# A change to a kernel

A Trainium2 kernel in raw Bass. Each change is traced through the code before it is run; then its result is given, and at the end why.

## The inputs

From the reference program:

~~~python
D_MODEL = 1024
BATCH = 1
SEQ = 128
DEPTH = 1
DEC_BATCH = 1
DEC_SEQ = 512
PAST_LEN = 128
GRID_W = 64
RMS_EPS = 1e-6
S5_WIDTH = D_MODEL // 2
S5_GROUP = 16
S5_GROUPS = S5_WIDTH // S5_GROUP
S5_STATE = 64
HG_HEADS = 4
HG_DK = 128
HG_DV = (D_MODEL // 2) // HG_HEADS
HG_WIDTH = HG_HEADS * HG_DV
HG_KW = HG_HEADS * HG_DK
HG_CHUNK = 64
N_EXPERTS = 16
N_GROUPS = 4
EXPERTS_PER_GROUP = N_EXPERTS // N_GROUPS
TOP_K = 2
D_FF = D_MODEL
MOE_BLOCK = 128
IN_COLS = S5_WIDTH + 3 * HG_KW + 2 * HG_WIDTH + 2 * D_MODEL
IN_SPLITS = (S5_WIDTH, S5_WIDTH + HG_KW, S5_WIDTH + 2 * HG_KW, S5_WIDTH + 3 * HG_KW,
             S5_WIDTH + 3 * HG_KW + HG_WIDTH, S5_WIDTH + 3 * HG_KW + 2 * HG_WIDTH,
             S5_WIDTH + 3 * HG_KW + 2 * HG_WIDTH + D_MODEL)
kernel_name = 'hybrid_s5_hgrn2_moe_diffusion_step'
~~~

The reference program's inputs, by name, type and shape:

~~~text
x_prompt: float32 [1, 128, 1024]
x_sample: float32 [1, 512, 1024]
state_s5_re: float32 [1, 1, 2, 32, 64]
state_s5_im: float32 [1, 1, 2, 32, 64]
state_hg: float32 [1, 1, 2, 4, 128, 128]
c: float32 [1, 1024]
c_ctx: float32 [1024]
w_ada: float32 [1, 1024, 6144]
b_ada: float32 [1, 6144]
norm1_w: float32 [1, 1024]
norm2_w: float32 [1, 1024]
w_in: float32 [1, 1024, 5120]
s5_lam_re: float32 [1, 2, 32, 64]
s5_lam_im: float32 [1, 2, 32, 64]
s5_log_step: float32 [1, 2, 32]
s5_b_re: float32 [1, 32, 64, 16]
s5_b_im: float32 [1, 32, 64, 16]
s5_c_re: float32 [1, 32, 16, 64]
s5_c_im: float32 [1, 32, 16, 64]
s5_d: float32 [1, 32, 16]
s5_w_glu: float32 [1, 512, 512]
s5_b_glu: float32 [1, 512]
hg_lb_logits: float32 [1, 2, 512]
hg_norm_w: float32 [1, 512]
w_br_s5: float32 [1, 512, 1024]
w_br_hg: float32 [1, 512, 1024]
w_out: float32 [1, 1024, 1024]
router_w: float32 [1024, 16]
router_b: float32 [16]
moe_w_gate: float32 [1, 16, 1024, 1024]
moe_w_up: float32 [1, 16, 1024, 1024]
moe_w_down: float32 [1, 16, 1024, 1024]
norm_f_w: float32 [1024]
~~~

## The kernel

This version passes the check below. Parts that the changes do not touch are left out, as marked.

~~~python
import itertools
import numpy as np
import concourse.bass as bass
from concourse import mybir
from contextlib import ExitStack
F32 = mybir.dt.float32
I32 = mybir.dt.int32
U8 = mybir.dt.uint8
ALU = mybir.AluOpType
ACT = mybir.ActivationFunctionType
AX = mybir.AxisListType
P = 128
D = 1024
KD = D // P
SAMPLE = 512
PROMPT = 128
TOK = SAMPLE + PROMPT
HALF = TOK // 2
CH = TOK // P
SCH = SAMPLE // P
EPS = 1e-6
BLK = 8
NB = TOK // BLK
SB = SAMPLE // BLK
PB = PROMPT // BLK
GROUPS, STATE, GC = 32, 64, 16
PAIRS = GROUPS // 2
SLOT = 2 * 2 * PAIRS
KW = (2 * BLK - 1) * GC
TWO_PI = 6.283185307179586
MAGIC = 12582912.0
HEADS = 4
LEVELS = 7
SMALL_LEVELS = 5
TILE = 32
EXPERTS, EGROUPS, EPG = 16, 4, 4
MB = 64
OVER = (2 * TOK - EXPERTS) // MB
NBLK = EXPERTS + OVER
X_ROWS = (NBLK + 2) * MB
# ... lines 41 to 47 stand in the diff
T_G = (54, 59, 64, 69)
TILES = T_MERGE + 3 * KD
RING = 6
GRP = 4
ADA_LATER = 8
K_STEP = 10
SMALL = {}
_at = 0
for _name, _n in (("lam_re", 32), ("lam_im", 32), ("log_step", 32), ("b_re", 256), ("b_im", 256), ("c_re", 256),
                  ("c_im", 256), ("h0", 64), ("cvec", 16), ("b_ada", 48), ("norm1", 8), ("norm2", 8),
                  ("lb_logits", 8), ("hg_norm", 4), ("b_glu", 4), ("s5_d", 8), ("router_b", 16),
                  ("pos_row", 32), ("pos_col", 256), ("id16", 16), ("count", 64)):
    SMALL[_name] = (_at, _n)
    _at += _n
SMALL_COLS = _at
CONST = {"ident": (0, 128), "ones": (128, 128), "before": (256, 128), "lower": (384, 16), "eps": (400, 1),
         "select": (402, 2), "ident32": (404, 32)}
CONST_COLS = 448
def hybrid_step(nc, x_t, x_rows, pos_rows, small, const, masks, stream, w_out, norm_f, hg_state, router_w,
                w_gate, w_up, w_down, y_rows, s5_new, hg_new):
    ctx = ExitStack()
    with ctx:
        def sem(name):
            return ctx.enter_context(nc.semaphore(name))
        base = nc.sbuf_base
        base = (base + 63) // 64 * 64
        def at(name, offset, shape, dt=F32):
            return nc.alloc_sbuf_tensor_at(name, shape, dt, offset=base + offset)
        top = [0]
        def put(name, shape, dt=F32):
            size = 4 if dt != U8 else 1
            for n in shape[1:]:
                size *= n
            here = top[0]
            top[0] = (here + size + 63) // 64 * 64
            return at(name, here, shape, dt)
        sm = put("small_params", [P, SMALL_COLS])
        cst = put("constants", [P, CONST_COLS])
        mask = put("masks", [P, SMALL_LEVELS, TILE], U8)
        mod = put("mod", [P, 48, 2])
        csil = put("c_silu", [P, KD, 32])
        scale1 = put("norm_scale1", [P, KD, 2])
        scale2 = put("norm_scale2", [P, KD, 2])
        lb = put("lower_bound", [P, 8])
        lb1 = put("one_minus_lb", [P, 8])
        dec = put("chunk_decay", [P, 2, HEADS, CH])
        gone = top[0]
        pw = put("powers", [P, BLK + 1, 2, 32])
        pwr = put("powers_reversed", [P, BLK + 1, 2, 32])
        bbar = put("b_bar", [P, 2, 2, PAIRS * GC + GC])
        arep = put("decay_re", [P, SLOT])
        aimp = put("decay_im", [P, SLOT])
        lt = put("lam_tmp", [P, 12, 32])
        sc1 = put("scan_tmp1", [P, 2, SLOT])
        sc2 = put("scan_tmp2", [P, 2, SLOT])
        dmat = put("skip_diag", [P, 8, GC])
        small_end = top[0]
        h_t = put("h_t", [P, KD, TOK])
        ring0 = top[0]
        ring = put("weight_ring", [P, RING, KD, P])
        qs0 = top[0]
        q = put("q", [P, HEADS, TOK])
        ff0 = top[0]
        ff = put("f_fwd", [P, HEADS, TOK])
        fb = put("f_bwd", [P, HEADS, TOK])
        v = put("v", [P, CH, 512])
        pool0 = top[0]
        m_lhs = put("m_lhs", [P, 2, 2, PAIRS, BLK + 1, GC])
# ... lines 116 to 123 left out
        end = top[0]
        top[0] = end + 2048
# ... lines 126 to 129 left out
        assert base + end <= nc.sbuf_usable_end, (base + end, nc.sbuf_usable_end)
        x_tt = at("x_t_sb", ff0, [P, KD, TOK])
        x_sq = at("x_squared", uf0, [P, KD, TOK])
        mask_f = at("masks_f32", ff0 + 20480, [P, SMALL_LEVELS, TILE])
        rms = at("rms", qs0, [P, 2, HALF])
        u_perm = at("u_permuted", uf0, [P, 4, BLK, NB])
        gpre = [at("g_pre0", w0, [P, 2, PAIRS, BLK, GC]), at("g_pre1", ff0, [P, 2, PAIRS, BLK, GC])]
        gt = [at("g_lhs0", w0, [P, 2, PAIRS, P]), at("g_lhs1", ff0, [P, 2, PAIRS, P])]
        kc = at("kernels", tmp0, [P, 8, KW])
        yg = at("s5_out", tmp0, [P, GROUPS, NB])
        g_t = at("gelu_t", gone, [P, 4, TOK])
        ys0 = end - 4 * TOK * 4
        y_s5 = at("y_s5", ys0, [P, 4, TOK])
        qd = [at("q_fwd", pool0, [P, HEADS, TOK]), at("q_bwd", pool0 + 10240, [P, HEADS, TOK])]
        kd = [at("k_fwd", pool0 + 20480, [P, HEADS, TOK]), at("k_bwd", pool0 + 30720, [P, HEADS, TOK])]
        k_sum = at("k_sum", ys0, [P, HEADS, TOK])
        k_both = [at("k_both0", pool0 + 40960, [P, HEADS, TOK]), at("k_both1", pool0 + 61440, [P, HEADS, TOK])]
        q_both = [at("q_both0", pool0 + 51200, [P, HEADS, TOK]), at("q_both1", pool0 + 71680, [P, HEADS, TOK])]
        att = at("att", pool0 + 40960, [P, CH, HEADS, P])
        kd_t = at("kd_t", pool0 + 51200, [P, 4, HEADS, P])
        st = at("hg_states", pool0 + 61440, [P, 2, CH, HEADS, P])
        assert pool0 + 61440 + 20480 <= ys0
        g_hg = at("g_out", qs0, [P, HEADS, TOK])
        o_sq = at("o_squared", pool0 + 30720, [P, 2, HEADS, P])
        orms = at("o_rms", pool0 + 34816, [P, 2, HEADS, P])
        o_sb = at("o_sb", pool0 + 38912, [P, HEADS, P])
        y_hg = at("y_hg", pool0 + 20480, [P, HEADS, TOK])
        merged = at("merged", qs0, [P, KD, TOK])
        gates = at("gates", qs0 + 20480, [P, 2, 2, 2, HALF])
        mtmp = at("merge_tmp", qs0 + 30720, [P, 2, HALF])
        diag = at("row_diag", qs0 + 33280, [P, 2, 512])
        a2_row = at("scale2_row", pool0, [P, 2, D])
        b2_row = at("shift2_row", pool0 + 8192, [P, 2, D])
        wo = at("w_out_sb", pool0 + 30720, [P, KD, D])
        xp = at("x_and_pos", pool0 + 63488, [P, 2, 2, D])
        x2 = at("x2", small_end, [P, CH, D])
        g2_row = at("gate2_row", ring0, [P, 2, D])
        nf_row = at("norm_f_row", ring0 + 8192, [P, D])
        g1_row = at("gate1_row", gone, [P, 2, D])
        h2 = at("h2", qs0 + 20480, [P, CH, D])
        h2_t = [at(f"h2_t{c}", ring0 + 12288 + 4096 * c if c < 3 else pool0 + 16384 + 4096 * (c - 3), [P, KD, P])
                for c in range(CH)]
        zero = at("zero", end, [P, 512])
        pick = at("last_tokens", ring0 + 17408, [P, 2, CH, 2, MB])
        pick0 = at("first_tokens", ring0 + 22528, [P, CH, MB])
        pick_t = at("last_tokens_t", qs0, [P, 2, CH, P])
        ada_rows = at("ada_rows", end, [P, GRP * P])
        assert base + end + 2048 <= nc.sbuf_usable_end
        ada_rows1 = [at(f"ada_rows1_{i}", pool0 + 2048 * i, [P, GRP * P]) for i in range(4)]
        ada_rows2 = [ada_rows, ada_rows_b]
        rt = at("router_tiles", gone, [P, 24, CH * EXPERTS])
        rcmp = at("router_compare", gone + 24 * 320, [P, 2, CH * EXPERTS * EPG])
        rint = at("router_ints", gone + 24 * 320 + 2560, [P, 80], I32)
        rw_scaled = at("router_w_scaled", end + 4096, [P, 2, KD, 32])
        rw_shift = at("router_w_shift", end + 6144, [P, KD, 2, EXPERTS])
        rbias = at("router_bias", end + 7168, [P, 2, EXPERTS])
        raw = at("router_raw", end + 7296, [P, CH, EXPERTS])
        part = at("router_parts", end + 7616, [P, 2, P])
        assert end + 7616 + 1024 <= top[0]
        rms2 = at("row_rms", gone + 24 * 320 + 2560 + 320, [P, 8 * CH])
        rw = at("router_w_sb", gone + 24 * 320 + 2560 + 512, [P, KD, EXPERTS])
        assert gone + 24 * 320 + 2560 + 512 + 512 <= small_end
        w_slot = [at(f"expert_w{s}", end - s * 4096, [P, KD, P]) for s in range(3 * KF)]
        x_blk = at("x_block", qs0, [P, D])
        x_blk_t = at("x_block_t", qs0 + 4096, [P, KD, MB])
        act_t = at("act_t", qs0 + 6144, [P, KF, MB])
        y_blk = at("y_block", qs0 + 8192, [P, 512])
        silu = at("silu_tmp", qs0 + 10240, [P, 2, MB])
# ... lines 198 to 205 stand in the diff
        ps = ctx.enter_context(nc.psum_tensor("ps", [P, 8, 512], F32))
        def pair(job):
            n = job % 3
            return ps[:, 2 * n:2 * n + 2, 0:HALF]
        def pair_flat(job):
            n = job % 3
            return ps[:, 2 * n:2 * n + 2, :]
        def bank(job):
            return ps[:, 6 + job % 2, :]
        u_dram = nc.dram_tensor("u_scratch", [4, P, BLK, NB], F32, kind="Internal").ap()
        g_dram = nc.dram_tensor("g_scratch", [GROUPS, GC, BLK, NB], F32, kind="Internal").ap()
        x_sorted = nc.dram_tensor("x_sorted", [X_ROWS, D], F32, kind="Internal").ap()
        y_sorted = nc.dram_tensor("y_sorted", [Y_ROWS, D], F32, kind="Internal").ap()
        small_in = sem("small_in")
        x_in = sem("x_in")
        const_in = sem("const_in")
        masks_in = sem("masks_in")
        tile_in = [sem(f"tile_in{s}") for s in range(RING)]
        tile_used = sem("tile_used")
        y_hg_ready = sem("y_hg_ready")
        wo_in = sem("wo_in")
        hg_out = sem("hg_out")
        xp_in = [sem(f"xp_in{s}") for s in range(2)]
        norm_f_in = sem("norm_f_in")
        x2_ready = sem("x2_ready")
        h2_ready = sem("h2_ready")
        x_scattered = sem("x_scattered")
        gu_in = [sem(f"gu_in{s}") for s in range(KF)]
        dn_in = [sem(f"dn_in{s}") for s in range(KF)]
        stage_in = [sem(f"stage_in{s}") for s in range(STAGED)]
        stage_full = sem("stage_full")
        slot_free = sem("slot_free")
        slot_filled = sem("slot_filled")
        gate_free = sem("gate_free")
        route_ready = sem("route_ready")
        gu_done = sem("gu_done")
        down_done = sem("down_done")
        fin_ready = sem("fin_ready")
        out_done = sem("out_done")
        s5_out = sem("s5_out")
        pool_step = sem("pool_step")
        mask_ready = sem("mask_ready")
        act_took = sem("act_took")
        u_stored = sem("u_stored")
        u_loaded = sem("u_loaded")
        zeroed = sem("zeroed")
        for_act = sem("for_act")
        m_ready = sem("m_ready")
        kc_ready = sem("kc_ready")
        w_loaded = sem("w_loaded")
        scan_done = sem("scan_done")
        g_stored = sem("g_stored")
        g_loaded = sem("g_loaded")
        y_s5_ready = sem("y_s5_ready")
        hg0_in = sem("hg0_in")
        states_ready = sem("states_ready")
        rw_in = sem("rw_in")
        rw_ready = sem("rw_ready")
        raw_logit = sem("raw_logit")
        x_blk_in = sem("x_blk_in")
        y_copied = sem("y_copied")
        xt_done = sem("xt_done")
        y_stored = sem("y_stored")
        y_zeroed = sem("y_zeroed")
        blocks_done = sem("blocks_done")
        got_in = [sem(f"got_in{s}") for s in range(CH)]
        pick_ready = sem("pick_ready")
# ... lines 273 to 328 left out
        def par(name):
            a, m = SMALL[name]
            return sm[:, a:a + m]
# ... lines 332 to 372 left out
        TILE_CHUNKS = ((0, 3), (3, CH))
        HALF_CHUNKS = ((0, 2), (2, 4), (4, CH))
        KV_CHUNKS = ((0, 1, 2, SCH), (3, 2, 1, SCH))
        RAW1 = (A["ada1a"], A["ada1a"] + 1, A["ada1b"], A["ada1b"] + 1)
        block = ctx.enter_context(nc.Block())
        @block.sync
        def _(sp):
            sp.dma_start(sm[:, :], small).then_inc(small_in, 16)
            sp.dma_start(x_tt[:, :, :], x_t).then_inc(x_in, 16)
            for s in range(RING):
                sp.dma_start(ring[:, s, :, :], stream[s, :, :, :]).then_inc(tile_in[s], 16)
                if s == 1:
                    sp.dma_start(cst[:, :], const).then_inc(const_in, 16)
            with sp.Fori(1, TILES // RING) as i:
                for s in range(RING):
                    sp.wait_ge(tile_used, i * RING + (s - RING + 1))
                    sp.dma_start(ring[:, s, :, :], stream[bass.ds(i * RING + s, 1), :, :, :]
                                 .rearrange("a p k c -> p (a k) c")).then_inc(tile_in[s], 16)
            for t in range(TILES // RING * RING, TILES):
                sp.wait_ge(tile_used, t - RING + 1)
                sp.dma_start(ring[:, t % RING, :, :], stream[t, :, :, :]).then_inc(tile_in[t % RING], 16)
            sp.wait_ge(y_hg_ready, CH)
            sp.dma_start(wo[:, :, :], w_out).then_inc(wo_in, 16)
            sp.wait_ge(hg_out, 32)
            for c in range(2):
                sp.dma_start(xp[:, c, 0, :], x_rows[c, :, :]).then_inc(xp_in[c], 16)
                sp.dma_start(xp[:, c, 1, :], pos_rows[c, :, :]).then_inc(xp_in[c], 16)
            sp.wait_ge(tile_used, TILES)
            sp.dma_start(nf_row[:, :], norm_f[0:1, :].partition_broadcast(P)).then_inc(norm_f_in, 16)
            def first_expert(slots):
                for n in slots:
                    f, kind = n // 3, n % 3
                    sp.dma_start(w_slot[n][:, :, :], (w_gate, w_up, w_down)[kind][0, f, :, :, :])\
                        .then_inc(dn_in[f] if kind == 2 else gu_in[f], 16)
            sp.wait_ge(zeroed, ZEROED)
            sp.wait_ge(y_zeroed, 32)
            first_expert(range(0, 4))
            for c in range(2, CH):
                sp.wait_ge(x2_ready, c - 1)
                sp.dma_start(xp[:, c % 2, 0, :], x_rows[c, :, :]).then_inc(xp_in[c % 2], 16)
                if c < SCH:
                    sp.dma_start(xp[:, c % 2, 1, :], pos_rows[c, :, :]).then_inc(xp_in[c % 2], 16)
            sp.wait_ge(for_dve, wo_job("W41") + 1)
            first_expert(range(9, 18))
            sp.wait_ge(x2_ready, CH)
            first_expert(range(4, 9))
            sp.wait_ge(h2_ready, CH)
            first_expert(range(21, 24))
            sp.wait_ge(act_took, h2_job("L", CH - 1) + 1)
            first_expert(range(18, 21))
            sp.wait_ge(x_scattered, 16 * 2 * CH)
            sp.dma_start(x_blk[0:MB, :], x_sorted[MB:2 * MB, :]).then_inc(x_blk_in, 16)
            sp.wait_ge(route_ready, 1)
            sp.wait_ge(xt_done, 1)
            def next_expert(n, staged):
                b = sp.value_load(rint[0:1, bass.ds(n + START, 1)], min_val=0, max_val=NBLK)
                e = sp.value_load(rint[0:1, bass.ds(n + EXPERT, 1)], min_val=0, max_val=EXPERTS - 1)
                for s in range(staged):
                    sp.wait_ge(slot_filled, n * STAGED + (s + 1 - STAGED))
                    sp.dma_start(stage[s], (w_gate, w_up)[s % 2][bass.ds(e, 1), s // 2, :, :, :]
                                 .rearrange("a p k c -> p (a k c)")).then_inc(stage_in[s], 16)
                sp.wait_ge(gu_done, b * KF + (staged // 2 + 1))
                sp.sem_inc(gate_free, 1)
                for f in range(staged // 2, KF):
                    if f > staged // 2:
                        sp.wait_ge(gu_done, b * KF + (f + 1))
                    sp.dma_start(w_slot[3 * f][:, :, :], w_gate[bass.ds(e, 1), f, :, :, :]
# ... lines 440 to 445 stand in the diff
                                 .rearrange("a p k c -> p (a k) c")).then_inc(dn_in[f], 16)
            with sp.Fori(1, EXPERTS - 1) as n:
# ... lines 448 to 456 stand in the diff
            sp.wait_ge(out_done, 16 * CH)
            sp.wait_ge(s5_out, 16)
        def dest(c, j):
            return rint[:, DEST + CH * j + c:DEST + 1 + CH * j + c]
        def toeplitz(eng, which, loaded):
            for s in which:
                lo = (BLK - 1 - s) * GC
                for r in range(4):
                    eng.dma_start(wt[s * GC:(s + 1) * GC, r, :, :],
                                  kc[r * 32:r * 32 + GC, :, lo:lo + P]).then_inc(loaded, 16)
        @block.gpsimd
        def _(pool):
            steps = [0]
            def done(ins):
                steps[0] += 1
                ins.then_inc(pool_step, 1)
                pool.wait_ge(pool_step, steps[0])
            pool.wait_ge(masks_in, 16)
            nc.gpsimd.tensor_copy(mask[:, :, :], mask_f[:, :, :]).then_inc(mask_ready, 1)
            pool.wait_ge(mask_ready, 1)
            pool.wait_ge(act_took, A["u"] + 4)
            pool.dma_start(u_dram.rearrange("m p s b -> p m (s b)"),
                           u_perm[:, :, :, :].rearrange("p m s b -> p m (s b)")).then_inc(u_stored, 16)
            pool.wait_ge(u_stored, 16)
            u_src = u_dram.rearrange("m p s b -> (m p) s b").rearrange("(g c) s b -> s c g b", c=GC)
            for s in range(BLK):
                pool.dma_start(uf[s * GC:(s + 1) * GC, :, :], u_src[s, :, :, :]).then_inc(u_loaded, 16)
            done(nc.gpsimd.memset(zero[:, :], 0.0))
            for r in range(0, X_ROWS, P):
                n = min(P, X_ROWS - r)
                pool.dma_start(x_sorted[r:r + n, :].rearrange("r (h d) -> r h d", h=2), bc(zero[0:n, :], 1, 2))\
                    .then_inc(zeroed, 16)
            for r in range(Y_ZERO, Y_ROWS, P):
                n = min(P, Y_ROWS - r)
                pool.dma_start(y_sorted[r:r + n, :].rearrange("r (h d) -> r h d", h=2), bc(zero[0:n, :], 1, 2))\
                    .then_inc(zeroed if r < Y_ROWS - 2 * P else y_zeroed, 16)
            pool.wait_ge(zeroed, ZEROED)
            pool.wait_ge(y_zeroed, 32)
            pool.wait_ge(kc_ready, 1)
            toeplitz(pool, range(BLK), w_loaded)
            pool.wait_ge(scan_done, 1)
            pool.dma_start(s5_new, xh[:, NB, :]).then_inc(s5_out, 16)
            for n in range(4):
                pool.wait_ge(act_took, mid_job("Y", n) + 1)
                g_dst = g_dram[8 * n:8 * n + 8, :, :, :].rearrange("g c t b -> t c g b")
                for t8 in range(BLK):
                    pool.dma_start(g_dst[t8, :, :, :], yg[t8 * GC:(t8 + 1) * GC, 8 * n:8 * n + 8, :])\
                        .then_inc(g_stored, 16)
                pool.wait_ge(g_stored, 16 * BLK * (n + 1))
                pool.dma_start(g_t[:, n, :], g_dram[8 * n:8 * n + 8, :, :, :].rearrange("g c t b -> (g c) (t b)"))\
                    .then_inc(g_loaded, 16)
            pool.wait_ge(for_dve, att_job("N31") + 1)
            pool.dma_start(st[:, 0, 0, :, :], hg_state[0, :, :, :].rearrange("h d v -> d h v")).then_inc(hg0_in, 16)
            pool.dma_start(st[:, 1, SCH - 1, :, :], hg_state[1, :, :, :].rearrange("h d v -> d h v"))\
                .then_inc(hg0_in, 16)
            pool.wait_ge(states_ready, 1)
            for d in range(2):
                pool.dma_start(hg_new[d, :, :, :].rearrange("h d v -> d h v"), st[:, d, SCH, :, :])\
                    .then_inc(hg_out, 16)
            pool.dma_start(rw[:, :, :], router_w).then_inc(rw_in, 16)
            pool.wait_ge(zeroed, ZEROED)
            pool.wait_ge(dest_ready, 1)
            pool.wait_ge(h2_ready, CH)
            for c in range(CH):
                for j in range(2):
                    pool.indirect_dma_start(out=x_sorted, out_offset=bass.IndirectOffsetOnAxis(ap=dest(c, j), axis=0),
                                            in_=h2[:, c, :], in_offset=None).then_inc(x_scattered, 16)
            pool.wait_ge(route_ready, 1)
            pool.sem_inc(y_copied, 1)
            for f in range(STAGED // 2):
                pool.wait_ge(gu_in[f], 32)
                pool.sem_inc(slot_filled, 2)
            with pool.Fori(1, EXPERTS - 1) as n:
                b = pool.value_load(rint[0:1, bass.ds(n + START, 1)], min_val=0, max_val=NBLK)
                for s in range(STAGED):
                    f = s // 2
                    pool.wait_ge(stage_in[s], n * 16)
                    pool.sem_inc(stage_full, 1)
                    if s % 2 == 0:
                        pool.wait_ge(gu_done, b * KF + (f + 1))
                        pool.sem_inc(slot_free, 1)
                    nc.gpsimd.tensor_copy(w_slot[3 * f + s % 2][:, :, :].rearrange("p k c -> p (k c)"), stage[s])\
                        .then_inc(slot_filled, 1)
            stored = pool.value_load(rint[0:1, LAST2:LAST2 + 1], min_val=EXPERTS - 2, max_val=NBLK - 2)
            pool.wait_ge(y_stored, stored * 32 + 32)
            pool.sem_inc(blocks_done, 1)
            pool.wait_ge(blocks_done, 1)
            for c in range(CH):
                if c >= 2:
                    pool.wait_ge(got_used, c - 1)
                for j in range(2):
                    pool.indirect_dma_start(out=got[2 * (c % 2) + j], out_offset=None, in_=y_sorted,
                                            in_offset=bass.IndirectOffsetOnAxis(ap=dest(c, j), axis=0))\
                        .then_inc(got_in[c], 16)
        @block.scalar
        def _(act):
            eps = con("eps")
            act.wait_ge(small_in, 16)
            act.wait_ge(c_zeroed, 1)
            nc.scalar.activation(csil[:, :, 0:2], par("cvec").rearrange("p (k v) -> p k v", v=2), ACT.Silu)\
                .then_inc(c_ready, 1)
            nc.scalar.activation(lt[:, 2, :], par("log_step"), ACT.Exp).then_inc(step_ready, 1)
            act.wait_ge(lb_sub, 1)
            nc.scalar.activation(lb[:, :], lb[:, :], ACT.Exp).then_inc(lb_exp, 1)
            def take(job, out, func, src=None, **kw):
                act.wait_ge(for_act, job + 1)
                nc.scalar.activation(out, pair(job) if src is None else src, func, **kw).then_inc(act_took, 1)
            def take_rows(job, out, count):
                take(job, out[:, 0:count * P], ACT.Copy, pair_flat(job)[:, 0, 0:count * P])
            act.wait_ge(x_ready, 1)
            nc.scalar.activation(x_sq[:, :, :], x_tt[:, :, :], ACT.Square).then_inc(sq_ready, 1)
            take_rows(RAW1[0], ada_rows1[0], GRP)
            act.wait_ge(angle_ready, 1)
            nc.scalar.activation(lt[:, 3, :], lt[:, 8, :], ACT.Exp)
            nc.scalar.activation(lt[:, 6, :], lt[:, 4, :], ACT.Sin)
            nc.scalar.activation(lt[:, 7, :], lt[:, 4, :], ACT.Sin, scale=0.5).then_inc(sin_ready, 1)
            take_rows(RAW1[1], ada_rows1[1], GRP)
            act.wait_ge(const_in, 16)
            act.wait_ge(for_act, A["ss1"] + 1)
            nc.scalar.activation(rms[:, :, :], pair(A["ss1"]), ACT.Ln, scale=1.0 / D, bias=eps).then_inc(rms_log, 1)
            act.wait_ge(rms_log, 1)
            nc.scalar.activation(rms[:, :, :], rms[:, :, :], ACT.Exp, scale=-0.5).then_inc(rms_ready, 1)
            act.wait_ge(rms_ready, 1)
            act.sem_inc(act_took, 1)
            take_rows(RAW1[2], ada_rows1[2], GRP)
            take_rows(RAW1[3], ada_rows1[3], GRP)
            for k in range(KD):
                act.wait_ge(xs_ready, k + 1)
                for cv, (lo, hi) in enumerate(((0, SAMPLE), (SAMPLE, TOK))):
                    last = nc.scalar.activation(h_t[:, k, lo:hi], x_tt[:, k, lo:hi], ACT.Identity,
                                                bias=mod[:, k, cv:cv + 1])
                last.then_inc(h_ready, 1)
            act.dma_start(mask_f[:, :, :], masks).then_inc(masks_in, 16)
            def halves(ap):
                return ap.rearrange("p (a t) -> p a t", a=2)
            for m in range(4):
                act.wait_ge(for_act, A["u"] + m + 1)
                for a in range(2):
                    last = nc.scalar.activation(u_perm[:, m, :, a * (NB // 2):(a + 1) * (NB // 2)],
                                                pair(A["u"] + m)[:, a, :].rearrange("p (b s) -> p s b", s=BLK), ACT.Copy)
                last.then_inc(act_took, 1)
            act.wait_ge(mask_ready, 1)
            for c in range(CH):
                take(A["v"] + c, v[:, c, :], ACT.Copy, pair_flat(A["v"] + c)[:, 0, :])
            for n in range(8):
                d, ri, half = n // 4, n // 2 % 2, n % 2
                job = A["gt"] + n
                take(job, gt[d][:, ri, 8 * half:8 * half + 8, :].rearrange("p (a i) c -> p a (i c)", a=2), ACT.Copy,
                     pair_flat(job))
            for n in range(8):
                d, ri, half = n // 4, n // 2 % 2, n % 2
                job = A["x"] + n
                c0 = d * 32 + ri * PAIRS + 8 * half
                src = pair(job).rearrange("p a (i b) -> p a i b", b=NB)
                act.wait_ge(for_act, job + 1)
                one = src[:, :, :, 0:SB - 1] if d == 0 else src[:, :, :, SB - 1:0:-1]
                two = src[:, :, :, SB:NB] if d == 0 else src[:, :, :, NB - 1:SB - 1:-1]
# ... lines 614 to 726 left out
            def square2(c):
# ... lines 728 to 731 left out
                nc.scalar.activation(rms2[:, 8 + c:9 + c], rms2[:, c:c + 1], ACT.Sqrt, scale=1.0 / D, bias=eps)\
# ... lines 733 to 769 left out
            act.sem_inc(y_stored, 32)
# ... lines 771 to 803 left out
            for c in range(CH):
# ... lines 805 to 808 left out
                nc.scalar.activation(rms2[:, 24 + c:25 + c], rms2[:, 16 + c:17 + c], ACT.Sqrt, scale=1.0 / D, bias=eps)\
                    .then_inc(fss_ready, 1)
        @block.vector
        def _(dve):
            steps = [0]
            vec = nc.vector
            def note(ins):
                steps[0] += 1
                ins.then_inc(dve_step, 1)
            def settle():
                dve.wait_ge(dve_step, steps[0])
            def done(ins):
                note(ins)
                settle()
# ... lines 823 to 1048 left out
            def take_diagonal():
                for a, (c0, c1) in enumerate(TILE_CHUNKS):
                    job = att_job(f"D{a}")
                    n = (c1 - c0) * HEADS
                    dve.wait_ge(for_dve, job + 1)
                    took(vec.scalar_tensor_tensor(att_d[:, c0:c1, :, :].rearrange("p c h t -> p (c h) t"),
                                                  compact(job, c1 - c0), float(P) ** -0.5, bc(con("ident32"), 1, n),
# ... lines 1056 to 1107 left out
            for m in range(HEADS):
                dve.wait_ge(act_took, q_job(m) + 1)
                for d in range(2):
                    last = vec.scalar_tensor_tensor(qd[d][:, m, :], q[:, m, :], float(P) ** -0.5, (ff, fb)[d][:, m, :],
# ... lines 1112 to 1244 left out
                    scale_logit(2)
                    scale_logit(3)
                norm2(c)
            scale_logit(CH - 1)
            vec.nop().then_inc(raw_logit, 1)
            def tile3(n, m=EXPERTS):
                return rt[:, n, 0:CH * m].rearrange("p (c e) -> p c e", c=CH)
            N_SC, N_SEL, N_RANK, N_GS, N_GR, N_M, N_W, N_D5, N_POS, N_CAR, N_CNT, N_OV, N_INC, N_OB, N_START, \
                N_AFTER, N_ROW, N_T1, N_T2, N_A, N_B = range(21)
            cmp1 = rcmp[:, 0, :].rearrange("p (g j k) -> p g j k", j=EPG, k=EPG)
            cmp2 = rcmp[:, 1, :].rearrange("p (g j k) -> p g j k", j=EPG, k=EPG)
            lower = con("lower").rearrange("p (j k) -> p j k", j=EPG)
            def ranks(out, vals, groups):
                other = vals.unsqueeze(2).broadcast_to((P, groups, EPG, EPG))
                own = vals.unsqueeze(3).broadcast_to((P, groups, EPG, EPG))
                c1, c2 = cmp1[:, 0:groups, :, :], cmp2[:, 0:groups, :, :]
                note(vec.tensor_tensor(c1, other, own, ALU.is_gt))
                done(vec.tensor_tensor(c2, other, own, ALU.is_equal))
                done(vec.tensor_tensor(c2, c2, bc(lower, 1, groups), ALU.mult))
                done(vec.tensor_tensor(c1, c1, c2, ALU.add))
                done(vec.tensor_reduce(out, c1, AX.X, ALU.add))
            dve.wait_ge(logit_in, 1)
            done(vec.tensor_tensor(tile3(N_SEL), tile3(N_SC), bc(par("router_b"), 1, CH), ALU.add))
            sel = rt[:, N_SEL, :].rearrange("p (g j) -> p g j", j=EPG)
            ranks(rt[:, N_RANK, :].rearrange("p (g j) -> p g j", j=EPG), sel, CH * EGROUPS)
            done(vec.tensor_scalar(rt[:, N_RANK, :], rt[:, N_RANK, :], 1.5, None, ALU.is_lt))
            done(vec.tensor_tensor(rt[:, N_T1, :], rt[:, N_SEL, :], rt[:, N_RANK, :], ALU.mult))
            done(vec.tensor_reduce(rt[:, N_GS, 0:20], rt[:, N_T1, :].rearrange("p (g j) -> p g j", j=EPG), AX.X, ALU.add))
            ranks(rt[:, N_GR, 0:20].rearrange("p (g j) -> p g j", j=EGROUPS),
                  rt[:, N_GS, 0:20].rearrange("p (g j) -> p g j", j=EGROUPS), CH)
            done(vec.tensor_scalar(rt[:, N_GR, 0:20], rt[:, N_GR, 0:20], 0.5, None, ALU.is_lt))
            vec.tensor_tensor(rt[:, N_M, :].rearrange("p (g j) -> p g j", j=EPG),
                              rt[:, N_RANK, :].rearrange("p (g j) -> p g j", j=EPG), bc(rt[:, N_GR, 0:20], 2, EPG),
                              ALU.mult).then_inc(sel_ready, 1)
            dve.wait_ge(sel_ready, 1)
            done(vec.tensor_tensor(rt[:, N_W, :], rt[:, N_SC, :], rt[:, N_M, :], ALU.mult))
            done(vec.tensor_reduce(rt[:, N_D5, 0:5], tile3(N_W), AX.X, ALU.add))
            done(vec.reciprocal(rt[:, N_D5, 0:5], rt[:, N_D5, 0:5]))
            done(vec.tensor_tensor(tile3(N_W), tile3(N_W), bc(rt[:, N_D5, 0:5], 2, EXPERTS), ALU.mult))
            job = V["prefix"]
            dve.wait_ge(for_dve, job + 1)
            pre = bank(job)
            note(vec.tensor_copy(rt[:, N_T2, :], pre[:, 80:160]))
            took(vec.tensor_copy(rt[:, N_POS, :], pre[:, 0:80]), job)
            settle()
            for c in range(1, CH):
                if c == 1:
                    done(vec.tensor_copy(tile3(N_CAR)[:, 1, :], tile3(N_T2)[:, 0, :]))
                else:
                    done(vec.tensor_tensor(tile3(N_CAR)[:, c, :], tile3(N_CAR)[:, c - 1, :], tile3(N_T2)[:, c - 1, :],
                                           ALU.add))
            note(vec.tensor_tensor(rt[:, N_CNT, 0:16], tile3(N_CAR)[:, CH - 1, :], tile3(N_T2)[:, CH - 1, :], ALU.add))
            done(vec.tensor_tensor(tile3(N_POS)[:, 1:, :], tile3(N_POS)[:, 1:, :], tile3(N_CAR)[:, 1:, :], ALU.add))
            note(vec.tensor_tensor(pick0[:, :, :], bc(par("count")[:, 0:MB], 1, CH), bc(tile3(N_POS)[:, :, 0], 2, MB),
                                   ALU.is_equal))
            settle()
            vec.tensor_tensor(pick0[:, :, :], pick0[:, :, :], bc(tile3(N_M)[:, :, 0], 2, MB), ALU.mult)\
                .then_inc(pick0_ready, 1)
            cnt, ov, inc, ob, start, after = (rt[:, n, 0:16] for n in (N_CNT, N_OV, N_INC, N_OB, N_START, N_AFTER))
            more = TOK // MB - 1
            over = rcmp[:, 0, 0:EXPERTS * more].rearrange("p (e j) -> p e j", e=EXPERTS)
            done(vec.tensor_scalar(ov, cnt, 1.0 / MB, None, ALU.mult))
            done(vec.tensor_tensor(over, bc(ov, 2, more), bc(par("count")[:, 1:1 + more], 1, EXPERTS), ALU.is_gt))
            done(vec.tensor_reduce(ov, over, AX.X, ALU.add))
            place, key, turn = (rt[:, N_GR, 20 + 16 * j:36 + 16 * j] for j in range(3))
            ids = par("count")[:, 0:EXPERTS]
            sq1, sq2 = (rcmp[:, j, 0:EXPERTS * EXPERTS].rearrange("p (e o) -> p e o", e=EXPERTS) for j in range(2))
            done(vec.scalar_tensor_tensor(key, cnt, float(EXPERTS), ids, ALU.mult, ALU.add))
# ... lines 1313 to 1322 stand in the diff
            done(vec.tensor_tensor(start, ob, place, ALU.add))
            note(vec.scalar_tensor_tensor(after, start, 1.0, ov, ALU.add, ALU.add))
            done(vec.scalar_tensor_tensor(tile3(N_ROW), bc(start, 1, CH), float(MB), tile3(N_POS), ALU.mult, ALU.add))
            big = float(1 << 20)
            done(vec.tensor_scalar(rt[:, N_T1, :], rt[:, N_M, :], -big, big, ALU.mult, ALU.add))
            note(vec.tensor_tensor(rt[:, N_A, :], rt[:, N_ROW, :], rt[:, N_T1, :], ALU.add))
            done(vec.tensor_tensor(rt[:, N_B, :], rt[:, N_ROW, :], rt[:, N_M, :], ALU.mult))
            note(vec.tensor_reduce(rt[:, N_D5, 0:5], tile3(N_A), AX.X, ALU.min))
            done(vec.tensor_reduce(rt[:, N_D5, 5:10], tile3(N_B), AX.X, ALU.max))
            for j, n in enumerate((N_A, N_B)):
                done(vec.tensor_tensor(tile3(n), tile3(n), bc(rt[:, N_D5, 5 * j:5 * j + 5], 2, EXPERTS), ALU.is_equal))
                done(vec.tensor_tensor(rt[:, n, :], rt[:, n, :], rt[:, N_W, :], ALU.mult))
                done(vec.tensor_reduce(rt[:, N_GS, 20 + 5 * j:25 + 5 * j], tile3(n), AX.X, ALU.add))
            vec.tensor_copy(rint[:, DEST:DEST + 2 * CH], rt[:, N_D5, 0:10]).then_inc(dest_ready, 1)
            own = bc(par("count")[:, 0:NBLK], 2, EXPERTS)
            r1 = rcmp[:, :, :].rearrange("p a n -> p (a n)")[:, 0:NBLK * EXPERTS].rearrange("p (j e) -> p j e", j=NBLK)
            done(vec.tensor_tensor(r1, own, bc(after, 1, NBLK), ALU.is_ge))
            done(vec.tensor_reduce(rt[:, N_T1, 0:NBLK], r1, AX.X, ALU.add))
            note(vec.tensor_copy(rint[:, 0:NBLK], rt[:, N_T1, 0:NBLK]))
            done(vec.tensor_tensor(sq2, bc(ids, 2, EXPERTS), bc(place, 1, EXPERTS), ALU.is_equal))
            done(vec.tensor_tensor(sq1, sq2, bc(start, 1, EXPERTS), ALU.mult))
            note(vec.tensor_reduce(turn, sq1, AX.X, ALU.add))
            done(vec.tensor_tensor(sq2, sq2, bc(ids, 1, EXPERTS), ALU.mult))
            done(vec.tensor_reduce(key, sq2, AX.X, ALU.add))
            done(vec.tensor_reduce(ob[:, 0:1], after, AX.X, ALU.max))
            note(vec.tensor_copy(rint[:, TOTAL:TOTAL + 1], ob[:, 0:1]))
            note(vec.tensor_copy(rint[:, EXPERT:EXPERT + EXPERTS], key))
            done(vec.tensor_scalar(rint[:, START:START + EXPERTS], turn, -1.0, None, ALU.add))
            note(vec.tensor_scalar(rint[:, LAST2:LAST2 + 1], ob[:, 0:1], -2.0, None, ALU.add))
            done(vec.tensor_scalar(rt[:, N_D5, 10:11], ob[:, 0:1], float(-MB), float(2 * MB), ALU.mult, ALU.add))
            vec.nop().then_inc(route_ready, 1)
            slots = bc(par("count")[:, 0:MB], 1, CH)
            hit1, hit2 = (rcmp[:, j, :].rearrange("p (c t) -> p c t", c=CH) for j in range(2))
            def last_places():
                done(vec.tensor_tensor(rt[:, N_A, 0:10], rt[:, N_D5, 0:10],
                                       rt[:, N_D5, 10:11].broadcast_to((P, 10)), ALU.add))
                note(vec.tensor_scalar(rt[:, N_A, 10:20], rt[:, N_A, 0:10], float(-MB), None, ALU.add))
            def last_hits(u):
                settle()
                note(vec.tensor_tensor(hit1, slots, bc(rt[:, N_A, 10 * u:10 * u + 5], 2, MB), ALU.is_equal))
                done(vec.tensor_tensor(hit2, slots, bc(rt[:, N_A, 10 * u + 5:10 * u + 10], 2, MB), ALU.is_equal))
                note(vec.tensor_tensor(hit1, hit1, bc(rt[:, N_GS, 20:25], 2, MB), ALU.mult))
                note(vec.tensor_tensor(hit2, hit2, bc(rt[:, N_GS, 25:30], 2, MB), ALU.mult))
            def last_pick(u):
                settle()
                note(vec.tensor_tensor(pick[:, u, :, 0, :], hit1, hit2, ALU.add))
                note(vec.tensor_tensor(pick[:, u, :, 1, :], hit1, hit2, ALU.add))
            last2 = dve.value_load(rint[0:1, LAST2:LAST2 + 1], min_val=EXPERTS - 2, max_val=NBLK - 2)
            def add_gathered(n):
                c, part = n // 4, n % 4
                cv = 0 if c < SCH else 1
                j = part % 2
                row = got[2 * (c % 2) + j]
                if part == 0:
                    dve.wait_ge(got_in[c], 32)
                if part < 2:
                    note(vec.scalar_tensor_tensor(row, row, rt[:, N_GS, 20 + 5 * j + c:21 + 5 * j + c],
                                                  g2_row[:, cv, :], ALU.mult, ALU.mult))
                    return
                settle()
                note(vec.tensor_tensor(x2[:, c, :], x2[:, c, :], row, ALU.add))
                if part == 3:
                    settle()
                    vec.nop().then_inc(got_used, 1)
            def take_last(u, cv):
                for half in range(2):
                    rows = slice(MB * half, MB * half + MB)
                    last = vec.tensor_tensor(y_last[rows, u, cv, :], ps[rows, 4, :],
# ... lines 1391 to 1446 left out
        def _(pe):
# ... lines 1448 to 1731 left out
            tile_products("D", k_sum, q)
# ... lines 1733 to 1896 left out
            with pe.Fori(0, NBLK) as i:
                with pe.If(i < blocks):
# ... lines 1899 to 1910 left out
                    for f in range(KF):
                        if f < STAGED // 2:
                            pe.wait_ge(slot_filled, e * STAGED + (2 * f + 2))
                        else:
                            pe.wait_ge(gu_in[f], e * 32 + 32)
# ... lines 1916 to 1939 left out
            def add_last(c, u):
                cv = 0 if c < SCH else 1
                pe.wait_ge(y_last_ready, 2 * u + cv + 1)
                for half in range(2):
                    rows = slice(MB * half, MB * half + MB)
                    last = mm(ps[:, 2 * (c % 2) + half, :], pick_t[rows, u, c, :], y_last[rows, u, cv, :],
# ... lines 1946 to 1974 left out
def _positions():
    quarter = D // 4
# ... lines 1977 to 1984 left out
def kernel(**inputs):
# ... lines 1986 to 1997 left out
        at, n = SMALL[name]
# ... lines 1999 to 2036 left out
    ins = {
        "x_t": x_all.T.reshape(KD, P, TOK).transpose(1, 0, 2),
        "x_rows": x_all.reshape(CH, P, D),
        "pos_rows": full.reshape(SCH, P, D),
# ... lines 2041 to 2044 left out
        "w_out": a["w_out"][0].reshape(KD, P, D).transpose(1, 0, 2),
        "norm_f": a["norm_f_w"].reshape(1, D),
# ... lines 2047 to 2052 left out
    outs = {"y_rows": (CH, P, D), "s5_new": (P, SLOT), "hg_new": (2, HEADS, P, P)}
# ... lines 2054 to 2063 left out
    y = np.asarray(r.results[0]["out_y_rows"]).reshape(TOK, D)
# ... lines 2065 to 2068 left out
~~~

## The check

Each version is built for the chip and then run in the instruction-level simulator with its race detector on. The run must end, and the outputs must be finite and agree with the reference within bounds. A version can fail by a data race, a semaphore race, a deadlock, NaN or inf, wrong values, a read of memory that it has not written, or a refusal by the build. The simulator fills memory that was never written with NaN and refuses most reads of bytes that still belong to an earlier tile. The race detector takes semaphore waits and drains, with what follows from them, as order. Queue order serves between TensorE's matmuls and transposes, except in the row-tile case below; on another engine it does not order a compute instruction's write after an earlier compute instruction's read, whatever the distance. It also counts as data races, when nothing orders them, two engines on one PSUM bank and 32-partition quadrant, reads included; two matmuls from different row tiles of one tiling mode into one bank and quadrant; and two Pool instructions in which different Q7 cores both read or both write the same 16 partitions, the cores being counted from each operand's start partition. A wait on an engine's compute instruction covers its earlier compute instructions. Most reads of SBUF or PSUM bytes last written under another tensor's name are refused, padding included.

## Change 1, to the kernel above

~~~diff
--- before.py
+++ after.py
@@ -41,7 +41,7 @@
 Y_ROWS = NBLK * MB
 DFF = 1024
 KF = DFF // P
-STAGED = 8
+STAGED = 10
 T_ADA1, T_U, T_V, T_FF, T_FB, T_Q, T_MERGE = 0, 16, 20, 24, 28, 32, 74
 T_ADA2 = (36, 41, 46, 50, 55, 60, 65, 70)
 T_GLU = (40, 45)
@@ -198,8 +198,9 @@
         y_last = at("y_last", qs0 + 10752, [P, 2, 2, 512])
         got = [at(f"gathered{i}", qs0 + 20480 + i * 4096, [P, D])[:, :] for i in range(4)]
         b_at = SMALL["b_re"][0]
-        stage = got + [at("staged0", qs0 + 36864, [P, D])[:, :], at("staged1", end + 4096, [P, D])[:, :], sm[:, b_at:b_at + D],
-                 at("staged3", ring0 + 12288, [P, D])[:, :]]
+        y_last_rows = y_last[:, :, :, :].rearrange("p u v n -> p (u v n)")
+        stage = [at("staged0", end + 4096, [P, D])[:, :], sm[:, b_at:b_at + D], at("staged2", ring0 + 12288, [P, D])[:, :],
+                 y_last_rows[:, 0:D], y_last_rows[:, D:2 * D], at("staged5", qs0 + 36864, [P, D])[:, :]] + got
         assert end + 8192 <= top[0] and len(stage) == STAGED and qs0 + 40960 <= end - 23 * 4096
         fin = [at(f"final{i}", pool0 + (10 + i) * 4096, [P, D]) for i in range(CH)]
         fsq = at("final_sq", pool0 + 15 * 4096, [P, D])
@@ -440,6 +441,10 @@
                                  .rearrange("a p k c -> p (a k) c")).then_inc(gu_in[f], 16)
                     sp.dma_start(w_slot[3 * f + 1][:, :, :], w_up[bass.ds(e, 1), f, :, :, :]
                                  .rearrange("a p k c -> p (a k) c")).then_inc(gu_in[f], 16)
+                if staged == 0:
+                    for f in range(STAGED // 2):
+                        sp.wait_ge(gu_in[f], 64)
+                        sp.sem_inc(slot_filled, 2)
                 for f in range(KF):
                     sp.wait_ge(down_done, b * KF + (f + 1))
                     sp.dma_start(w_slot[3 * f + 2][:, :, :], w_down[bass.ds(e, 1), f, :, :, :]
@@ -448,9 +453,6 @@
                 next_expert(n, STAGED)
             with sp.Fori(EXPERTS - 1, EXPERTS) as n:
                 next_expert(n, 0)
-            for f in range(STAGED // 2):
-                sp.wait_ge(gu_in[f], 64)
-                sp.sem_inc(slot_filled, 2)
             for c in range(CH):
                 sp.wait_ge(fin_ready, c + 1)
                 sp.dma_start(y_rows[c, :, :], fin[c][:, :]).then_inc(out_done, 16)
@@ -1313,10 +1315,9 @@
             done(vec.memset(key[:, 0:1], -1.0))
             done(vec.tensor_tensor(sq1, bc(key, 2, EXPERTS), bc(key, 1, EXPERTS), ALU.is_gt))
             done(vec.tensor_reduce(place, sq1, AX.X, ALU.add))
-            note(vec.tensor_scalar(turn, place, -2.0, float(2 * EXPERTS), ALU.mult, ALU.add))
-            done(vec.tensor_scalar(place, place, 2.0, -1.0, ALU.mult, ALU.add))
+            note(vec.tensor_scalar(turn, place, -2.0, float(2 * EXPERTS - 1), ALU.mult, ALU.add))
+            done(vec.tensor_scalar(place, place, 2.0, None, ALU.mult))
             done(vec.tensor_tensor(place, place, turn, ALU.min))
-            done(vec.tensor_scalar(place, place, 0.0, None, ALU.max))
             done(vec.tensor_tensor(sq1, bc(place, 2, EXPERTS), bc(place, 1, EXPERTS), ALU.is_gt))
             done(vec.tensor_tensor(sq1, sq1, bc(ov, 1, EXPERTS), ALU.mult))
             done(vec.tensor_reduce(ob, sq1, AX.X, ALU.add))
~~~

### Trace

1. The hunks.
- Hunk 1: `STAGED` 8 to 10; touches `stage_in`, the `slot_filled` counts, loops over `STAGED // 2` (4 to 5).
- Hunk 2: `stage` reordered and grown to ten; two entries are views of `y_last`; `got` moves to `stage[6..9]`.
- Hunks 3 and 4: the `gu_in >= 64` / `slot_filled += 2` block moves inside `next_expert`, before the `down_done` loop, for `staged == 0`.
- Hunk 5: the formula for `place` and `turn`; the `max` with 0 goes.

2. Hunk 5. `sq1[e,o] = key[e] > key[o]`, so the rank r counts smaller keys. Expert 0 has key -1, so r = 0. Keys `cnt*16 + id` are distinct. Old place: max(0, min(2r-1, 32-2r)). New: min(2r, 31-2r). r = 0..7 gives 0, 2, .., 14 (r=7: min(14,17)). r = 8 gives min(16,15) = 15, r = 9 gives 13, r = 15 gives 1. This is a permutation of 0..15 with expert 0 at place 0, as `first_expert` and `pick0` need; nothing is negative. The `note` on `turn` and the in-place `done` on `place` are neighbours as before: the new multiply writes `place` after an unsettled read, but the old line had that same shape with the same operands, and only constants differ. The removed `done` carried only its own settle; the `min` before it still settles. The last place now goes to r = 8 instead of the old one (2r-1 = 15 also at r = 8), so it is the same expert.

3. Counts of `slot_filled`. Pool first adds 2 for f = 0..4: 10. For n = 1 SP waits `n*10 + s + 1 - 10` = 1..10, met by those. Pool's copies for n bring the value from 10n to 10n+10. SP at n = 2, s = 0 waits 11: the copy out of `stage[0]` for n = 1, so the reload follows the read. PE waits `e*10 + 2f + 2` for f < 5: e = 1, f = 4 gives 20, the last copy of n = 1. After n = 14 the value is 150. PE at e = 15 waits 152..160, supplied by SP. The counts agree.

4. `gu_in`. For f < 5: 32 from `first_expert`, none in staged trips, 32 from the last expert: 64, as waited. For f >= 5: 32 a trip, so `e*32 + 32` holds. f = 4 changes class on SP, Pool and PE alike, all through `STAGED // 2`.

5. The moved block. Does SP's +2 race with Pool's increments? At n = 15 SP waits `gu_done >= b*8 + f + 1` for every f up to 7 before the block. START holds `turn - 1`, the block before the expert's first, so this is the last block of place 14, whose gate and up products waited for `slot_filled` up to 150. Pool's increments are all behind, and SP's follow in steps of 2.
Deadlock? SP now waits on its own DMAs (`gu_in[f] >= 64`), already issued, before the `down_done` loop. Nothing there depends on PE. The `w_down` loads for the last expert are issued slightly later but are still issued. No cycle.
Register use: the block sits in `Fori(15, 16)`, constants only.

6. New addresses. `y_last` is `[P,2,2,512]` fp32, 8192 bytes at qs0+10752..18944. `silu` ends at 10240+512 = 10752; `got[0]` starts at 20480. The views `0:D` and `D:2D` are 4096 bytes each, contiguous, under the name `y_last`, so no foreign-name read arises: DMA writes, Pool reads the same name. The length is 6 + 4 = 10, as asserted. No new allocation is made; there are two more semaphores.

7. First write of the `y_last` region. The last earlier tenant: `merged` (qs0..20480); `pick_t`, `[P,2,5,128]` = 5120 bytes at qs0, stops short of 10752. SP stages only after `x_scattered`, `route_ready` and `xt_done >= 1`. The scatter follows `h2_ready`, which follows `x2`, which follows the output projection that reads `merged`. SP also waited `x2_ready >= CH` itself. `merged` is dead by then.
`got` and `staged5` overlay `h2` (qs0+20480..40960); `x_scattered >= 160` covers the scatter's reads, and these buffers were stages before under the same waits.

8. Last use of `stage[3]`, `stage[4]` against `take_last`. The last staged trip is n = 14. Pool's copy out of `stage[3]` raises `slot_filled` to 144, `stage[4]` to 145. `take_last` on DVE writes `y_last[rows, u, cv, :]` from `ps[rows, 4, :]`, the down result of one of the last two blocks (`last_places` offsets by `-MB*total + 2*MB`; LAST2 = total-2). Block total-2 belongs to place 14 or 15, since each expert holds at least one block (`after = start + 1 + ov`). For place 14, PE waited `slot_filled >= 14*10 + 2f + 2`: 144 at f = 1, 146 at f = 2, 150 at f = 4, before the products that feed the down result. DVE must wait for that result to read PSUM bank 4. So the Pool reads precede the DVE write through PE. For place 15 the order is later still. The DVE wait in front of `take_last` is left out; the read of bank 4 needs it in the passing code. No staging DMA follows n = 14, as n = 15 has `staged == 0`. The later reads in `add_last` see DVE's bytes: both halves of rows, each u and cv.
One point on step 3: could a PE wait of 144 be met with other increments? Before 150 only Pool increments, in its own order, and the check counts a wait on an engine's compute instruction as covering its earlier compute instructions.

9. `got` against the gathers. The gathers wait `y_stored >= stored*32 + 32` after the Pool loop. With ACT's initial 32, this means blocks 0..total-3 are stored. That block can belong to place 13, which does not cover Pool's copies of n = 14 out of `got`, now `stage[6..9]`. Is the gather's write ordered after those reads? The gather is issued on Pool after the copies, and the Trainium skill, GPSIMD Engine Reference, warns that consecutive Pool instructions are no barrier. In the old code `got` was `stage[0..3]` with the same exposure: block total-3 stored implied nothing about n = 14 copies there either, beyond Pool's own `sem_inc(blocks_done)` / `wait_ge(blocks_done, 1)` pair and the `gu_done` waits. That pair stands unchanged between the last copy and the first gather, and is independent of position in `stage`, except that the copies are now the last four issued. Whether a sequencer increment follows completion of earlier Pool work is not settled by the printed lines. In old order, the Pool's later waits (`stage_in[s]`, `gu_done` of place 13's last block) did not cover its own copies either, so the pair was the only closing line then and serves equally now.

10. Forecast. Counts and placement close on printed waits; the `y_last` reuse also rests on the DVE wait that is left out. The riskiest new access is DVE's write of `y_last` after Pool's reads of `stage[3..4]`, closed by `pe.wait_ge(slot_filled, e * STAGED + (2 * f + 2))`. The residual risk is a race of the gathers with the last copies from `got`, resting on the `blocks_done` pair. A pass is expected; a data race is the next most likely.

Verdict before the run: it passes the check (chance of passing: 73 in 100).

### Result

The version failed with a data race.

~~~text
RaceCondition: Single-core race (core 0)
WRITE(gathered0_179) without proper synchronization with prior op READ(gathered0_179) which is Pool instruction #266, but this WRITE is only synchronized with Pool instructions through #261. The current op is SDMA packets on SWDGE queue 0 (qPoolDynamic) engines 0,1,2,3,4,5,6,7,8,9,10,11,12,13,14,15 (#123 on engine 0).
Prior Instruction I-856 :  PL TensorCopy out=[dt.float32@expert_w9_158_set:[[1024, 128], [1, 1024]]] in=[dt.float32@gathered0_179_set:[[1024, 128], [1, 1024]]]  update:S[slot_filled]++1
Current Instruction I-890 :  PL DMACopy out=[dt.float32@gathered0_179_set:[[1024, 128], [1, 1024]]] in=[dt.float32@y_sorted_set:[[1024, 2240], [1, 1024]], dt.int32@router_ints_141_set+36:[[80, 128], [1, 1]], R[Pool_last_index_888]] queue=qPoolDynamic mode=Copy oob_is_err=True cce_op=AluOpType.bypass single_packet=False ant_dge_precooked=False  update:S[got_in0]+=16
~~~

## Trying a fix

Step 9 named this hazard, then wrongly let `blocks_done` close it. Prior op #266 is Pool's copy of `stage[6]`, `got[0]`, into `w_slot[9]`; I-890 is the first gather, covered only through #261. Pool must wait for its own 10 + 14 * 10 = 150 `slot_filled` counts. DVE's `y_last` write likely has PE's wait.

~~~diff
--- before.py
+++ after.py
@@ -541,4 +541,5 @@
                         .then_inc(slot_filled, 1)
             stored = pool.value_load(rint[0:1, LAST2:LAST2 + 1], min_val=EXPERTS - 2, max_val=NBLK - 2)
+            pool.wait_ge(slot_filled, (EXPERTS - 1) * STAGED)
             pool.wait_ge(y_stored, stored * 32 + 32)
             pool.sem_inc(blocks_done, 1)
~~~

The wait for 150 covers every Pool copy, so all four gather buffers are free before the first gather. SP's later increments of 2 follow `gu_done` of place 14's last block, hence PE's waits up to 150, so they cannot stand in for a copy. All 150 counts come without the gathers, so no deadlock is added. The remaining risk is a second race in the reused `y_last` or in left-out lines. Chance of passing: 86 in 100.

The patched version passed the check.

The run confirms that the wait for 150 closes the race; the patched version was not run on a chip. The patch cures the fault and keeps the change. It orders slightly more than is needed: the first two gathers need only the copies up to `slot_filled` 148, yet also wait for the last two. The remark on DVE's `y_last` write rests on left-out lines, and hunk 5 was not tested alone.

## Why change 1 failed

On Pool, queue order does not order a write after a compute instruction's earlier read; a wait or a drain has to. `pool.sem_inc(blocks_done, 1)` is attached to no copy, and the Trainium skill, PSUM — Partial Sum Buffer, states that a sequencer-only increment can fire before earlier instructions complete. What protected `got` as `stage[0..3]` is likely a cover of the last trip through `y_stored`, by ACT and PE lines that are left out.

Whether a chip is exposed too, with gathered rows replacing weights still being copied, was not run.

The trace in hindsight. Step 9 noted that block total-3 can belong to place 13, so that the wait on `y_stored` may leave Pool's copies of n = 14 uncovered, then closed on the passing code: "the pair was the only closing line then and serves equally now". It called the completion question "not settled by the printed lines", although the PSUM page settles it. The copies signal only through `.then_inc(slot_filled, 1)`, and Pool had no printed wait on `slot_filled` before the patched version, so nothing printed ordered the gathers after values 147 to 150. Step 9 noted that "the copies are now the last four issued" and drew nothing from it. "Independent of position in `stage`" was unchecked, and the cover likely stops part-way through the last trip.

Step 2 compared the old and new owner for place 15 but not for place 14. Place 14 moves from rank 9 to rank 7, which can change who owns block total-3; whether that contributes was not run. Step 10 called DVE's write of `y_last` the riskiest new access and ranked the gathers below it, although the gathers were the pair with no closing wait on the copies.

To carry over. When a buffer that an engine's copy reads is later overwritten by a DMA, issued from that engine's queue or another, look for a wait, direct or through other engines' waits, that covers the buffer's last copy, or, for a DMA from that engine's own queue, an explicit drain between the two. Look again when the order of the copies changes, since a wait may cover only the earlier ones. A `sem_inc` and `wait_ge` pair on the sequencer, with no wait on the copies and no drain before it, is no such wait.
